# A change to a kernel

A Trainium2 kernel in raw Bass. Each change is traced through the code before it is run; then its result is given, and at the end why.

## The inputs

From the reference program:

~~~python
D_MODEL = 1024
BATCH = 1
SEQ = 256
DEPTH = 2
GRID_W = 64
CTX_LEN = 256
NORM_EPS = 1e-6
ROPE_THETA = 10000.0
Q_BLOCK = 128
GDN_HEADS = 8
GDN_DK = 64
GDN_DV = 64
GDN_CONV = 5
GDN_CHUNK = 64
GDN_QK_W = GDN_HEADS * GDN_DK
GDN_V_W = GDN_HEADS * GDN_DV
MLA_HEADS = 8
MLA_NOPE = 64
MLA_ROPE = 32
MLA_V = 64
MLA_Q_LORA = 256
MLA_KV_LORA = 128
NA_HEADS = 8
NA_DIM = 64
NA_WIN_H = 8
NA_WIN_W = 16
NA_W = NA_HEADS * NA_DIM
GQA_HEADS = 8
GQA_KV_HEADS = 2
GQA_DIM = 64
D_FF = -(-(8 * D_MODEL) // (3 * 256)) * 256
EVEN_SPLITS = (2 * GDN_QK_W + GDN_V_W, GDN_V_W, 2 * GDN_HEADS, 2 * GDN_HEADS, MLA_Q_LORA, MLA_KV_LORA, MLA_ROPE)
ODD_SPLITS = (NA_W, NA_W, NA_W, GQA_HEADS * GQA_DIM, GQA_KV_HEADS * GQA_DIM, GQA_KV_HEADS * GQA_DIM)
IN_EVEN = sum(EVEN_SPLITS)
IN_ODD = sum(ODD_SPLITS)
MIX_EVEN = GDN_V_W + MLA_HEADS * MLA_V
MIX_ODD = NA_W + GQA_HEADS * GQA_DIM
N_EVEN = (DEPTH + 1) // 2
N_ODD = DEPTH // 2
HEAD_DIM = 64
ATTN_WIDTH = D_MODEL // 2
KV_HEADS = 2
def setup_inputs(seed=0):
    out = dict(first_inputs(seed))
    for name, value in second_inputs(seed + 1).items():
        if name != "x":
            out[name + "_2"] = value
    return out
def setup_inputs(seed=0):
    import zlib
    import numpy as np
    out = dict(_drawn_inputs(seed))
    spreads = {}
    factors = {'mla_q_norm': 4.703,
     'mla_kv_norm': 2.98,
     'na_rpb': 12.351,
     'gqa_q_norm': 4.458,
     'gqa_k_norm': 4.477,
     'conv_ln_b_2': 4.665,
     'gdn_out_norm': 2.921}
    for name, (base, spread) in spreads.items():
        noise = np.random.default_rng([zlib.crc32(name.encode()), seed]).standard_normal(out[name].shape)
        drawn = base * np.exp(spread * noise) if base else spread * noise
        out[name] = jnp.asarray(drawn.astype(out[name].dtype))
    for name, factor in factors.items():
        out[name] = (out[name] * factor).astype(out[name].dtype)
    return out
~~~

## The kernel

This version passes the check below. Parts that the changes do not touch are left out, as marked.

~~~python
from contextlib import ExitStack
import concourse.bass as bass
from concourse import mybir
import numpy as np
F32 = mybir.dt.float32
I32 = mybir.dt.int32
ALU = mybir.AluOpType
ACT = mybir.ActivationFunctionType
AX = mybir.AxisListType.X
P = 128
D = 1024
KT = D // P
S = 256
T2 = 2 * S
GRID = 64
# ... lines 16 to 20 left out
HEADS = 8
# ... lines 22 to 27 left out
def columns(width, start=0):
    return [list(range(start + P * i, start + P * (i + 1))) for i in range(width // P)]
EVEN_ODD = [0, 2, 4, 6, 1, 3, 5, 7]
def even_in_columns():
    ab = [[2048 + 8 * i + h for i in range(4) for h in EVEN_ODD] + [-1] * 32 + list(range(2464, 2496)) + [-1] * 32]
    return columns(2048) + ab + columns(256, 2080) + columns(128, 2336)
# ... lines 34 to 36 left out
def pack_tiles(w, tiles, rows=None):
    rows = np.arange(w.shape[0]) if rows is None else rows
    out = []
    for t in tiles:
        t = np.array(t)
        b = np.zeros((len(rows), P), np.float32)
        b[:, t >= 0] = w[rows][:, t[t >= 0]]
        out.append(b.reshape(-1, P, P))
    return np.concatenate(out)
def pack_rows(w, tiles):
    b = pack_tiles(w, tiles)
# ... lines 48 to 51 left out
def weight_blocks(x):
    out = []
    mods = [pack_rows(x["w_mod"][i], columns(512, 512 * n)) for i in range(2) for n in range(12)]
    out += mods[:4]
    out.append(pack_tiles(x["w_in_even"][0], even_in_columns()))
    out += mods[4:]
    kv = x["mla_w_kv_up"][0]
    out.append(pack_tiles(x["mla_w_q_up"][0], [list(range(96 * h, 96 * h + 96)) + [-1] * 32 for h in range(HEADS)]))
    out.append(pack_tiles(kv, [[128 * h + i for h in (2 * j, 2 * j + 1) for i in range(64)] for j in range(4)]))
    out.append(pack_tiles(kv, [[128 * h + 64 + i for h in (2 * j, 2 * j + 1) for i in range(64)] for j in range(4)]))
    out.append(pack_tiles(x["w_out_even"][0], columns(D)))
    for i in range(2):
        if i == 1:
            w = x["w_in_odd"][0]
            out.append(pack_tiles(w, columns(512)))
            out.append(pack_tiles(w, paired(1536)))
            out.append(pack_tiles(w, columns(512, 512)))
            out.append(pack_tiles(w, columns(128, 2048)))
            out.append(pack_rows(w, columns(512, 1024)))
            out.append(pack_rows(w, columns(128, 2176)))
            rows = np.concatenate([np.arange(512)] + [np.array(t) for t in paired(512)])
            out.append(pack_tiles(x["w_out_odd"][0], columns(D), rows))
        out.append(interleaved(pack_tiles(x["w_ffn_gate"][i], columns(FF)), pack_tiles(x["w_ffn_up"][i], columns(FF)), KT))
        out.append(pack_tiles(x["w_ffn_down"][i], columns(D)))
# ... lines 76 to 87 stand in the diff
        pool = np.zeros((256, 256), np.float32)
        for g in range(4):
            pool[64 * g:64 * g + 64, 64 * g:64 * g + 64] = x["pool_w_2"][i, g]
        out.append(np.stack([pool[:P, :P], pool[P:, P:]]))
        rows = np.concatenate([np.array(t) for t in paired(0)] + [np.arange(512, 1024)])
        out.append(pack_tiles(x["w_out_2"][i], columns(D), rows))
        out.append(pack_tiles(x["w_up_2"][i], columns(FF2)))
        out.append(pack_tiles(x["w_down_2"][i], columns(D)))
        out.append(pack_tiles(x["ple_gate_2"][i], columns(D)))
        out.append(pack_tiles(x["ple_proj_2"][i], columns(D)))
# ... lines 98 to 112 left out
def constant_parts():
# ... lines 114 to 118 left out
    c["mirror"] = same & (i % CHUNK == CHUNK - 1 - j % CHUNK)
# ... lines 120 to 123 left out
    for d in range(2):
        for lv in range(6):
            b = 1 << lv
            lo, hi = (i, j) if d == 0 else (j, i)
            levels.append((i // (2 * b) == j // (2 * b)) & (lo % (2 * b) < b) & (hi % (2 * b) >= b))
# ... lines 129 to 147 left out
    col, kc = GRID - 1 - (q % GRID), np.arange(GRID)[None, :]
    start = np.clip(col - 8, 0, GRID - 16)
# ... lines 150 to 152 left out
    c["half_pi"] = np.full((P, 1), np.pi / 2)
    c["eps"] = np.full((P, 1), EPS)
    c["ln_eps"] = np.full((P, 1), LN_EPS)
# ... lines 156 to 162 left out
VECTOR_SIZES = {
    "cond": 16, "b_mod": 96, "g_pre_mix": 16, "g_post_mix": 16, "g_pre_ffn": 16, "g_post_ffn": 16,
    "gdn_conv": 60, "gdn_out_norm": 1, "mla_q_norm": 2, "mla_kv_norm": 1, "gqa_q_norm": 1, "gqa_k_norm": 1,
    "norm_mix_pre": 16, "conv_dw": 2 * 2 * CONV, "conv_b": 4, "conv_ln_g": 4, "conv_ln_b": 4, "pool_scale": 4,
    "norm_mix_post": 16, "norm_mlp_pre": 16, "norm_mlp_post": 16,
}
def vector_parts(x):
# ... lines 170 to 183 left out
    for n in ("norm_mix_pre", "conv_b", "conv_ln_g", "conv_ln_b", "pool_scale", "norm_mix_post", "norm_mlp_pre", "norm_mlp_post"):
        v[n] = cols(x[n + "_2"])
    return v
class Counter:
    def __init__(self, sem):
        self.sem, self.n = sem, 0
    def reserve(self, k):
        b = self.n
        self.n += k
        return b
def need(eng, deps):
    for sig, count in deps:
        if count > 0:
            eng.wait_ge(sig.sem, count)
class Plan:
    ENGINES = ("sync", "gpsimd", "scalar", "vector", "tensor")
    def __init__(self, nc, ctx, const_at, vector_at, n_blocks):
# ... lines 201 to 205 left out
        self.const = self.sbuf("constants", sum(n for _, n in const_at.values()))
        self.vec = self.sbuf("vector_params", sum(n for _, n in vector_at.values()))
        self.ring = self.sbuf("weight_ring", RING * CB * P).rearrange("p (r n) -> p r n", r=RING)
        self.psum = ctx.enter_context(nc.psum_tensor("banks", [P, 8, 512], F32))
        self.chunk_arrived = [self.counter(f"chunk_arrived_{i}") for i in range(RING)]
# ... lines 211 to 213 left out
        self.steps = {"vector": self.counter("vector_order"), "scalar": self.counter("scalar_order")}
    def sbuf(self, name, n, dt=F32):
        return self.ctx.enter_context(self.nc.sbuf_tensor(name, [P, n], dt))[:, :]
    def counter(self, name):
        if name not in self.counters:
            self.counters[name] = Counter(self.ctx.enter_context(self.nc.semaphore(name)))
        return self.counters[name]
# ... lines 221 to 228 left out
    def next_blocks(self, n, done):
# ... lines 230 to 241 left out
    def add(self, **programs):
        self.programs.append(programs)
# ... lines 244 to 251 left out
def matmul_stage(K, n_m, n_k, rhs, T, evac, deps, who=None, k_ready=None, rows=None, name="product", banks=(0, 1, 2, 3)):
    who = who or (lambda m: "scalar")
    made, out = K.counter("products"), {e: K.counter(f"taken_out_by_{e}") for e in ("scalar", "vector")}
    b = made.reserve(n_m)
    after = []
    for m in range(n_m):
        e = out[who(m)]
        after.append((e, e.reserve(1) + 1))
    first = [K.next_blocks(n_k, (made, b + m + 1)) for m in range(n_m)]
    nb = len(banks)
    def tensor(pe):
        need(pe, deps)
        for m in range(n_m):
            if m >= nb:
                need(pe, [after[m - nb]])
            lo, hi = rows(m) if rows else (0, P)
            for k in range(n_k):
                if m == 0 and k_ready:
                    need(pe, k_ready(k))
                K.arrived(pe, first[m] + k)
                mm = pe.matmul(K.psum[lo:hi, banks[m % nb], 0:T], K.block(first[m] + k)[:, lo:hi], rhs(k), start=(k == 0), stop=(k == n_k - 1))
            mm.then_inc(made.sem, 1)
    def taker(mine):
        def program(eng):
            for m in range(n_m):
                if who(m) == mine:
                    lo, hi = rows(m) if rows else (0, P)
                    eng.wait_ge(made.sem, b + m + 1)
                    evac(eng, m, K.psum[lo:hi, banks[m % nb], 0:T]).then_inc(out[mine].sem, 1)
        return program
    K.add(tensor=tensor, scalar=taker("scalar"), vector=taker("vector"))
    last = {}
    for sig, count in after:
        last[sig.sem.name if hasattr(sig.sem, "name") else id(sig)] = (sig, count)
    return list(last.values())
def token_stage(K, n_k, width, lhs, n_t, evac, deps, banks=(0, 1, 2, 3)):
    made, out = K.counter("products"), K.counter("taken_out_by_scalar")
    b, e = made.reserve(1), out.reserve(n_t)
    n = -(-width // P)
    first = K.next_blocks(n_k * n, (made, b + 1))
    def tensor(pe):
        need(pe, deps)
        for k in range(n_k):
            K.arrived(pe, first + k * n)
            for t in range(n_t):
                mm = pe.matmul(K.bank(banks[t], width), lhs(k, t), K.block(first + k * n, n)[:, 0:width], start=(k == 0), stop=(k == n_k - 1))
        mm.then_inc(made.sem, 1)
    def scalar(act):
        act.wait_ge(made.sem, b + 1)
        for t in range(n_t):
            evac(act, t, K.bank(banks[t], width)).then_inc(out.sem, 1)
    K.add(tensor=tensor, scalar=scalar)
    return [(out, e + n_t)]
def scale_stage(K, groups, T, lhs, scale, apply, deps, eps="eps", n_apply=None, src_ready=None):
# ... lines 306 to 309 left out
    def scalar(act):
        need(act, deps)
        i = 0
        for g, tiles in enumerate(groups):
            for t, src in enumerate(tiles):
# ... lines 315 to 318 left out
                act.activation(K.square[:, i % K.n_square, 0:T], src, ACT.Square).then_inc(squared.sem, 1)
# ... lines 320 to 323 left out
            act.activation(K.root[:, g % 2, 0:T], K.bank(4 + g % 2, T), ACT.Sqrt, bias=K.c(eps), scale=scale).then_inc(rooted.sem, 1)
# ... lines 325 to 340 left out
    K.add(scalar=scalar, tensor=tensor, vector=vector)
# ... lines 342 to 362 left out
    K.add(scalar=scalar)
# ... lines 364 to 377 left out
class Modulation:
    def __init__(self, K, layer, n, silu, mod, product_bank, turned_bank):
        self.K, self.layer, self.n, self.silu, self.mod = K, layer, n, silu, mod
# ... lines 381 to 393 left out
    def keep(self, act):
# ... lines 395 to 397 left out
        act.activation(self.row, self.K.bank(self.banks[0]), ACT.Copy).then_inc(self.sig[1].sem, 1)
# ... lines 399 to 403 left out
    def add(self, dve):
        need(dve, self.after(2))
        bias = self.K.v("b_mod").rearrange("p (l m) -> p l m", l=2)[:, self.layer, 4 * self.n:4 * self.n + 4]
        two = self.K.bank(self.banks[1]).rearrange("p (j c x) -> p j c x", j=4, c=2)[:, :, :, 0]
        dve.tensor_tensor(out=self.mod[:, self.layer, 4 * self.n:4 * self.n + 4, :], in0=two, in1=bc(bias, 2, 2), op=ALU.add).then_inc(self.sig[3].sem, 1)
# ... lines 409 to 426 left out
    K.add(tensor=tensor, scalar=scalar, vector=vector)
# ... lines 428 to 434 left out
    K.add(vector=vector)
    return [(sig, b + 1)]
def attention_stage(K, units, length, n_q, scale, q, k, values, bias, out, deps, buf, place="ident"):
# ... lines 438 to 443 left out
    def tensor(pe):
        need(pe, deps)
        def score(i):
# ... lines 447 to 449 left out
            ps = K.bank(i % 2, length)
# ... lines 451 to 477 left out
    def scalar(act):
        for i in range(n + 1):
            if i < n:
# ... lines 481 to 483 left out
                act.activation(prob[:, i % 2, 0:length], K.bank(i % 2, length), ACT.Exp, bias=small[:, 2 + i % 2:3 + i % 2], scale=scale).then_inc(probed.sem, 1)
            if i >= 1:
# ... lines 486 to 490 left out
                act.activation(probT[:, u % 2, 0:nk, t * P:t * P + P], K.bank(2 + j % 2, length).rearrange("p (k n) -> p k n", k=nk), ACT.Copy).then_inc(turned_out.sem, 1)
    def vector(dve):
        step = K.in_turn(dve, "vector")
        def normalise(u):
            dve.wait_ge(weighed.sem, we + u + 1)
            p = 64 * (u % 2)
            ps = K.bank(4 + u % 2, n_q * P)
            step(dve.reciprocal(rec[p:p + 64, 0:n_q * P], ps[64 - p:128 - p, :]))
            dve.tensor_tensor(out=out(u), in0=ps[p:p + 64, :], in1=rec[p:p + 64, 0:n_q * P], op=ALU.mult).then_inc(normed.sem, 1)
        for i in range(n + 4):
            if i < n:
# ... lines 502 to 505 left out
                dve.tensor_scalar(small[:, 2 + i % 2:3 + i % 2], small[:, i % 2:i % 2 + 1], -scale, None, ALU.mult).then_inc(maxed.sem, 1)
            if i >= 4 and (i - 4) % n_q == n_q - 1:
                normalise((i - 4) // n_q)
    K.add(tensor=tensor, scalar=scalar, vector=vector)
    return [(normed, no + units)]
def rope_stage(K, items, rot, T, deps, tmp):
    turned, done = K.counter("rotated"), K.counter("roped")
    n = len(items)
    b, e = turned.reserve(n), done.reserve(n)
    def tensor(pe):
        need(pe, deps)
        for i, (x, lo, hi, *_) in enumerate(items):
            if i >= 2:
                pe.wait_ge(done.sem, e + i - 1)
            pe.matmul(K.psum[lo:hi, 4 + i % 2, 0:T], rot[lo:hi, lo:hi], x, start=True, stop=True).then_inc(turned.sem, 1)
    def vector(dve):
        step = K.in_turn(dve, "vector")
        need(dve, deps)
        for i, (x, lo, hi, cos, sin, out) in enumerate(items):
# ... lines 525 to 528 left out
            ins.then_inc(done.sem, 1)
            if i < n - 1:
                dve.wait_ge(done.sem, e + i + 1)
    K.add(tensor=tensor, vector=vector)
    return [(done, e + n)]
def feed_forward(K, u, T, n_f, hidden, tmp, y, deps, k_ready):
    made, gated, mixed = K.counter("pairs"), K.counter("gated"), K.counter("hidden")
# ... lines 536 to 539 left out
    def tensor(pe):
        need(pe, deps)
        for i in range(2 * n_f):
            if i >= 4:
                pe.wait_ge(mixed.sem, h + i // 2 - 1)
# ... lines 545 to 550 left out
    def scalar(act):
        for f in range(n_f):
            act.wait_ge(made.sem, b + 2 * f + 1)
            if f >= 2:
                act.wait_ge(mixed.sem, h + f - 1)
            act.activation(tmp[:, f % 2, 0:T], K.bank(2 * f % 4, T), ACT.Silu).then_inc(gated.sem, 1)
    def vector(dve):
        for f in range(n_f):
            dve.wait_ge(gated.sem, g + f + 1)
            dve.wait_ge(made.sem, b + 2 * f + 2)
            dve.tensor_tensor(out=hidden[:, f, 0:T], in0=K.bank((2 * f + 1) % 4, T), in1=tmp[:, f % 2, 0:T], op=ALU.mult).then_inc(mixed.sem, 1)
    K.add(tensor=tensor, scalar=scalar, vector=vector)
# ... lines 563 to 582 left out
def gate_stage(K, u, rows2, kpe, G, deps, k_ready):
    made, out, at_act, at_dve, done = (K.counter(n) for n in ("gate_products", "gate_out", "gate_scalar", "gate_vector", "gates_ready"))
# ... lines 585 to 607 left out
    def vector(dve):
# ... lines 609 to 620 left out
        ins.then_inc(done.sem, 1)
    def scalar(act):
        step = K.in_turn(act, "scalar")
        act.wait_ge(made.sem, b + 2)
        act.activation(kpe[64:96, :], K.psum[64:96, 0, :], ACT.Copy).then_inc(out.sem, 1)
        act.activation(ea, rows2[:, 0:16], ACT.Exp).then_inc(at_act.sem, 1)
        act.wait_ge(at_dve.sem, sv + 1)
        act.activation(beta, ab[:, :, 16:32], ACT.Sigmoid).then_inc(at_act.sem, 1)
        step(act.activation(mag, x, ACT.Abs))
        act.activation(ex, mag, ACT.Exp, scale=-1.0).then_inc(at_act.sem, 1)
# ... lines 631 to 637 left out
    K.add(tensor=tensor, vector=vector, scalar=scalar)
    return [(out, o + 1), (done, rd + 1), (at_act, sa + 5)]
def turn_stage(K, src, dst, deps):
# ... lines 641 to 650 left out
    def scalar(act):
        for t in range(4):
            act.wait_ge(turned.sem, b + t + 1)
            act.activation(dst[:, t, :], K.bank(6 + t % 2), ACT.Copy).then_inc(out.sem, 1)
    K.add(tensor=tensor, scalar=scalar)
    return [(out, e + 4)]
def delta_unit(K, B, G, d, t, fill, adds, deps):
# ... lines 658 to 662 left out
    kb, kbe, kd, vb, kbT, QK, U, W, QD, new = (B[n] for n in ("kb", "kbe", "kd", "vb", "kbT", "QK", "U", "W", "QD", "new"))
# ... lines 664 to 759 left out
    def scalar(act):
# ... lines 761 to 767 left out
        act.activation(kbT.rearrange("p i n -> p (i n)"), K.bank(2), ACT.Copy).then_inc(sg["d_kbT_out"].sem, 1)
        if fill[2]:
            fill[2].keep(act)
        for lv in range(1, 6):
            for gr in range(2):
                hit(act, "d_prod", 2 * lv + gr + 1)
                act.activation(A[:, 4 * gr:4 * gr + 4, :], four(gr), ACT.Copy).then_inc(sg["d_prod_out"].sem, 1)
        hit(act, "d_uw")
        act.activation(U, K.bank(0), ACT.Copy)
        act.activation(W.rearrange("p i n -> p (i n)"), K.bank(1), ACT.Copy).then_inc(sg["d_uw_out"].sem, 1)
        if fill[3]:
            fill[3].keep(act)
    def vector(dve):
# ... lines 781 to 786 left out
        dve.tensor_tensor(out=nat(kb), in0=nat(ktok[:, t, :]), in1=coef(G["beta"][:, t, hh]), op=ALU.mult).then_inc(sg["d_kb"].sem, 1)
# ... lines 788 to 808 left out
        def mask(lv, gr):
# ... lines 810 to 850 left out
    K.add(tensor=tensor, scalar=scalar, vector=vector)
    return [(sg["d_o_out"], at["d_o_out"] + 1), (sg["d_uw_out"], at["d_uw_out"] + 1)]
def even_mixer(K, R, u, deps, k_ready, mod_pieces):
# ... lines 854 to 859 left out
    conv = [conv_area.get(2, S) for _ in range(2)]
# ... lines 861 to 883 left out
    def scalar(act):
        act.wait_ge(clear.sem, cb + 1)
        for m in range(17):
            if m < 12:
# ... lines 888 to 890 left out
                act.activation(pads[m % 2][:, :, 2:2 + S], K.bank(m % 4).rearrange("p (s n) -> p s n", s=2), ACT.Copy).then_inc(padded.sem, 1)
            if 1 <= m <= 12:
                act.wait_ge(convolved.sem, cv + m)
                act.activation(qkvT[:, m - 1, :].rearrange("p (s n) -> p s n", s=2), conv[(m - 1) % 2], ACT.Silu).then_inc(silued.sem, 1)
# ... lines 895 to 897 left out
    def vector(dve):
        step = K.in_turn(dve, "vector")
        for m in range(12):
# ... lines 901 to 903 left out
            x, o = pads[m % 2], conv[m % 2]
# ... lines 905 to 910 left out
    K.add(tensor=tensor, scalar=scalar, vector=vector, gpsimd=gpsimd)
    ready_qkv, ready_gate = [(silued, si + 12)], [(go, gb + 4)]
    ready_g = gate_stage(K, u, R.rows, kpe, G, ready_gate, lambda k: [])
    lora = matmul_stage(K, 3, KT, lambda k: u[:, k, :], T,
                        lambda e, m, ps: e.activation((qd[:, m, :] if m < 2 else kvd[:, 0, :]), ps, ACT.Copy), ready_g)
# ... lines 916 to 922 left out
    ga = Area(R.u, R.y, R.arena[:, 10240:], R.m[:, 2048:])
    B = {"mats": [ga.get(8, P) for _ in range(5)], "ktok": ga.get(4, 512), "vtok": ga.get(4, 512)}
    for n in ("kb", "kbe", "kd", "vb", "U", "new"):
        B[n] = ga.get(512)
    B["kbT"], B["W"], B["QD"] = ga.get(4, P), ga.get(4, P), ga.get(4, P)
    B["QK"] = ga.get(8, P)
# ... lines 929 to 935 left out
    zero = K.counter("states_cleared")
    z = zero.reserve(1)
# ... lines 938 to 942 left out
    K.add(gpsimd=clear_states)
# ... lines 944 to 966 left out
    ma = Area(R.u, R.y, R.arena)
    q, k = ma.get(8, T), ma.get(8, T)
    ma = Area(R.arena[:, 10240:], R.arena[:, 0:8192])
    values = ma.get(4, 8, P)
    buf = attention_buffers(K, ma)
    tmp = ma.get(2, T)
    filled, fb = K.counter("ones_filled"), None
    fb = filled.reserve(1)
    K.add(gpsimd=lambda pool: (need(pool, rk), pool.memset(values, 1.0).then_inc(filled.sem, 1)))
    mq = matmul_stage(K, HEADS, 2, lambda kk: qd[:, kk, :], T, lambda e, m, ps: e.activation(q[0:96, m, :], ps, ACT.Copy), rk + rq, rows=lambda m: (0, 96))
    def nope(e, m, ps):
        e.activation(k[0:64, 2 * m, :], ps[0:64, :], ACT.Copy)
        return e.activation(k[0:64, 2 * m + 1, :], ps[64:128, :], ACT.Copy)
    mk = matmul_stage(K, 4, 1, lambda kk: kvd[:, 0, :], T, nope, mq)
    def value(e, t, ps):
        v = ps.rearrange("p (i q n) -> p i q n", i=4, q=2)
        o = values[:, t].rearrange("p (i q) n -> p i q n", q=2)
        e.activation(o[:, :, 0, 0:64], v[:, :, 0, :], ACT.Copy)
        return e.activation(o[:, :, 1, 64:128], v[:, :, 1, :], ACT.Copy)
    mv = token_stage(K, 1, 512, lambda kk, t: kvd[:, 0, t * P:t * P + P], 4, value, mk + [(filled, fb + 1)])
    lat = slice(S, T2)
    items = [(q[0:96, h, lat], 0, 96, K.c("mla_cos")[0:96], K.c("mla_sin")[0:96], q[0:96, h, lat]) for h in range(HEADS)]
    items.append((kpe[64:96, lat], 64, 96, K.c("mla_cos")[64:96], K.c("mla_sin")[64:96], kpe[64:96, lat]))
    rr = rope_stage(K, items, K.c("rot_mla"), S, mv, tmp)
    spread, sb = K.counter("rotary_key_spread"), None
    sb = spread.reserve(1)
    K.add(vector=lambda dve: (need(dve, rr), dve.tensor_copy(k[64:96], bc(kpe[64:96, :], 1, 8)).then_inc(spread.sem, 1)))
    ready = rr + [(spread, sb + 1)] + mv + mk
    for c0, length in ((S, T2), (0, S)):
        ready = attention_stage(K, HEADS, length, 2, 96 ** -0.5,
                                lambda h, t, c0=c0: q[0:96, h, c0 + t * P:c0 + t * P + P], lambda h, n=length: k[0:96, h, 0:n],
                                lambda h, kt: values[:, kt, h, :], None,
                                lambda h, c0=c0: R.mix[64 * (h % 2):64 * (h % 2) + 64, 4 + h // 2, c0:c0 + S], ready, buf)
# ... lines 1000 to 1002 left out
def odd_mixer(K, R, u, deps, k_ready, table_ready):
    area = Area(R.arena, R.y)
    nq, gq, nk, gk = area.get(4, S), area.get(4, S), area.get(4, T2), area.get(1, T2)
    nv, gv = area.get(4, 8, P), area.get(4, 2, P)
    buf = attention_buffers(K, area)
    tmp = area.get(2, T2)
    lat = slice(S, T2)
    filled = K.counter("ones_filled")
    fb = filled.reserve(1)
    def fill(pool):
        need(pool, deps)
        pool.memset(nv, 1.0)
        pool.memset(gv, 1.0).then_inc(filled.sem, 1)
    K.add(gpsimd=fill)
    r = matmul_stage(K, 8, KT, lambda k: u[:, k, lat], S,
                     lambda e, m, ps: e.activation(nq[:, m, :] if m < 4 else gq[:, m - 4, :], ps, ACT.Copy), deps, k_ready=k_ready)
    r = matmul_stage(K, 5, KT, lambda k: u[:, k, :], T2,
                     lambda e, m, ps: e.activation(nk[:, m, :] if m < 4 else gk[:, 0, :], ps, ACT.Copy), r)
    def value(e, t, ps):
        v = ps.rearrange("p (i q n) -> p i q n", i=4, q=2)
        o = nv[:, t].rearrange("p (i q) n -> p i q n", q=2)
        e.activation(o[:, :, 0, 0:64], v[:, :, 0, :], ACT.Copy)
        return e.activation(o[:, :, 1, 64:128], v[:, :, 1, :], ACT.Copy)
    def group_value(e, t, ps):
        e.activation(gv[:, t, 0, 0:64], ps[:, 0:64], ACT.Copy)
        return e.activation(gv[:, t, 1, 64:128], ps[:, 64:128], ACT.Copy)
    tokens = lambda k, t: u[:, k, t * P:t * P + P]
    r = token_stage(K, KT, 512, tokens, 4, value, r + [(filled, fb + 1)])
    r = token_stage(K, KT, P, tokens, 4, group_value, r)
    def head_norm(x, gain):
        def apply(dve, g, rs, emit):
            emit(dve.scalar_tensor_tensor(out=x(g), in0=x(g), scalar=K.v(gain), in1=rs, op0=ALU.mult, op1=ALU.mult))
        return apply
    _, _, r = scale_stage(K, [[gq[:, g, :]] for g in range(4)], S, K.c("halves"), 1.0 / 64, head_norm(lambda g: gq[:, g, :], "gqa_q_norm"), r)
    _, _, r = scale_stage(K, [[gk[:, 0, :]]], T2, K.c("halves"), 1.0 / 64, head_norm(lambda g: gk[:, 0, :], "gqa_k_norm"), r)
    items = [(x, 0, P, K.c("gqa_cos"), K.c("gqa_sin"), x) for x in [gq[:, g, :] for g in range(4)] + [gk[:, 0, lat]]]
    r = rope_stage(K, items, K.c("rot_gqa"), S, r, tmp)
    table = R.table
# ... lines 1041 to 1069 stand in the diff
    ab, sb = a.reserve(1), b.reserve(1)
    ang, turns, quarter = R.angle, R.turns, R.quarter
    two_pi = 2 * np.pi
    c1 = 6.28125
    c2 = float(np.float32(np.round((two_pi - c1) * 2 ** 22) / 2 ** 22))
    c3 = float(np.float32(two_pi - c1 - c2))
    def vector(dve):
        need(dve, deps)
        step = K.in_turn(dve, "vector")
        step(dve.tensor_copy(ang, R.positions))
        step(dve.tensor_scalar(ang, ang, K.c("dsa_freq"), None, ALU.mult))
        step(dve.tensor_scalar(turns, ang, 1.0 / two_pi, 12582912.0, ALU.mult, ALU.add))
        step(dve.tensor_scalar(turns, turns, 12582912.0, None, ALU.subtract))
        for part in (c1, c2, c3):
            step(dve.scalar_tensor_tensor(out=ang, in0=turns, scalar=-part, in1=ang, op0=ALU.mult, op1=ALU.add))
        dve.tensor_scalar(ang, ang, 3.1415925, -3.1415925, ALU.min, ALU.max).then_inc(a.sem, 1)
    def scalar(act):
        act.wait_ge(a.sem, ab + 1)
        K.in_turn(act, "scalar")(act.activation(quarter, ang, ACT.Abs))
        act.activation(R.dsa_sin, ang, ACT.Sin)
        act.activation(R.dsa_cos, quarter, ACT.Sin, bias=K.c("half_pi"), scale=-1.0).then_inc(b.sem, 1)
    K.add(vector=vector, scalar=scalar)
    return [(b, sb + 1)]
def sparse_mixer(K, R, layer, u, deps, k_ready):
    area = Area(R.arena, R.y)
    q, kk, qi, ki = area.get(4, S), area.get(1, S), area.get(8, S), area.get(1, S)
    ga, gs = area.get(2, S), area.get(2, S)
    cpad = area.get(2, CONV - 1 + S)
    ppad = area.get(2, 16 + S)
    values, wi = area.get(2, 2, P), area.get(2, 16)
    buf = attention_buffers(K, area)
    tmp = area.get(2, S)
    mask = area.get(2, S)
    relu = area.get(2, S)
    work, top = area.get(S), area.get(8)
    acc, xc = area.get(2, S), area.get(2, S)
    sums = [area.get(2, 16 + S) for _ in range(4)]
    z = area.get(2, S)
    cleared = K.counter("pads_cleared")
    cb = cleared.reserve(1)
    def clear(pool):
        need(pool, deps)
        pool.memset(cpad[:, :, 0:CONV - 1], 0.0)
        pool.memset(ppad[:, :, 0:16], 0.0)
        for x in sums:
            pool.memset(x[:, :, 0:16], 0.0)
# ... lines 1116 to 1143 stand in the diff
            ins = dve.tensor_scalar(acc[:, m, :], cpad[:, m, 0:S], dw[:, layer, m, 0:1], col("conv_b", m), ALU.mult, ALU.add)
        step(ins)
        for j in range(1, CONV):
            for m in range(2):
                ins = dve.scalar_tensor_tensor(out=acc[:, m, :], in0=cpad[:, m, j:j + S], scalar=dw[:, layer, m, j:j + 1], in1=acc[:, m, :], op0=ALU.mult, op1=ALU.add)
            if j < CONV - 1:
                step(ins)
        ins.then_inc(conv.sem, 1)
        prev = ppad
        for n, s in enumerate(sums):
            w = 1 << n
            lo = 2 * w - 1
            step(dve.tensor_tensor(out=s[:, :, lo:], in0=prev[:, :, lo:], in1=prev[:, :, lo - w:16 + S - w], op=ALU.add))
            prev = s
        count = K.c("pool_count").rearrange("p (m n) -> p m n", m=2)
        for n, s in enumerate(sums):
            rows, m = slice(64 * (n % 2), 64 * (n % 2) + 64), n // 2
            ins = dve.tensor_tensor(out=z[rows, m, :], in0=s[rows, m, 16:], in1=count[rows, m, :], op=ALU.mult)
        step(ins)
        dve.tensor_tensor(out=z, in0=z, in1=ppad[:, :, 16:], op=ALU.subtract).then_inc(conv.sem, 1)
    K.add(vector=convolve)
    mean, centred = K.counter("channel_means"), K.counter("centred")
# ... lines 1166 to 1172 stand in the diff
    def centre(dve):
        dve.wait_ge(mean.sem, mb + 1)
        for m in range(2):
# ... lines 1176 to 1181 stand in the diff
        emit(ins)
    _, _, rc = scale_stage(K, [[xc[:, 0, :], xc[:, 1, :]]], S, K.c("ones"), 1.0 / 256, scaled, [(centred, xb + 1)], eps="ln_eps")
    act_done = K.counter("conv_activated")
    ad = act_done.reserve(1)
    def activate(act, after=rc):
        need(act, after)
        for m in range(2):
            ins = act.activation(xc[:, m, :], xc[:, m, :], ACT.Silu, bias=col("conv_ln_b", m), scale=col("conv_ln_g", m))
# ... lines 1190 to 1198 stand in the diff
    db, rb, ab, kb = dots.reserve(32), relued.reserve(32), added.reserve(32), masked.reserve(1)
    causal = K.c("causal").rearrange("p (t n) -> p t n", t=2)
    def dot_products(pe):
        need(pe, rr)
        for i in range(32):
            t, h = divmod(i, 16)
            p = 64 * (h % 2)
            if i >= 2:
                pe.wait_ge(relued.sem, rb + i - 1)
            pe.matmul(K.bank(i % 2, S), qi[p:p + 64, h // 2, t * P:t * P + P], ki[p:p + 64, 0, :], start=True, stop=True).then_inc(dots.sem, 1)
    def relus(act):
        for i in range(32):
            act.wait_ge(dots.sem, db + i + 1)
            if i >= 2:
                act.wait_ge(added.sem, ab + i - 1)
            act.activation(relu[:, i % 2, :], K.bank(i % 2, S), ACT.Relu).then_inc(relued.sem, 1)
    def select(dve):
        need(dve, rr)
        step = K.in_turn(dve, "vector")
        for t in range(2):
            for h in range(16):
                i = 16 * t + h
                dve.wait_ge(relued.sem, rb + i + 1)
                if h:
                    dve.wait_ge(added.sem, ab + i)
                    ins = dve.scalar_tensor_tensor(out=work, in0=relu[:, i % 2, :], scalar=wi[:, t, h:h + 1], in1=work, op0=ALU.mult, op1=ALU.add)
                else:
                    ins = dve.tensor_scalar(work, relu[:, i % 2, :], wi[:, t, h:h + 1], None, ALU.mult)
                ins.then_inc(added.sem, 1)
            dve.wait_ge(added.sem, ab + 16 * t + 16)
            step(dve.tensor_tensor(out=work, in0=work, in1=causal[:, t, :], op=ALU.add))
            for _ in range(TOPK // 8):
                step(dve.max(top, work))
                step(dve.match_replace(work, top, work, TAKEN))
            step(dve.tensor_scalar(mask[:, t, :], work, TAKEN / 2, NEG, ALU.is_gt, ALU.mult))
# ... lines 1234 to 1243 stand in the diff
def program(nc, weights, const, vectors, x, p_in, rows, rpb, positions, out, const_at, vector_at, n_blocks):
    with ExitStack() as ctx:
        K = Plan(nc, ctx, const_at, vector_at, n_blocks)
        R = Regions()
        h = K.sbuf("residual", KT * T2).rearrange("p (k n) -> p k n", k=KT)
        R.u, R.y, R.m = K.sbuf("normed", KT * T2), K.sbuf("branch", KT * T2), K.sbuf("mix", KT * T2)
        u, y, R.mix = (a.rearrange("p (k n) -> p k n", k=KT) for a in (R.u, R.y, R.m))
        R.arena = K.sbuf("arena", 10820 + 4096)
        K.n_square = 2
        K.square = K.sbuf("squares", 2 * T2).rearrange("p (i n) -> p i n", i=2)
        K.root = K.sbuf("roots", 2 * T2).rearrange("p (i n) -> p i n", i=2)
        K.inverse = K.sbuf("inverses", 2 * T2).rearrange("p (i n) -> p i n", i=2)
        K.small = K.sbuf("attention_small", 4)
# ... lines 1257 to 1259 left out
        R.rows = K.sbuf("decay_rows", 32)
        R.positions = K.sbuf("position_row", S, I32)
        gate = K.sbuf("gates", 64 * 11 + 16 + 128 + 64)
        ga = Area(gate)
        R.gate = {n: ga.get(4, 16) for n in ("x", "mag", "ex", "lg", "g", "beta")}
        R.gate["ea"] = ga.get(16)
        R.gate |= {n: ga.get(2, 4, 8) for n in ("gc", "egc", "ekd", "diff")}
        R.gate |= {"gl_raw": ga.get(2, 4, 16), "gl": ga.get(2, 8, 4)}
        loaded = K.counter("inputs_loaded")
        silued = K.counter("condition")
        lb = loaded.reserve(16 * 6)
        def load(act):
            for dst, src in ((K.const, const), (K.vec, vectors), (h.rearrange("p k n -> p (k n)"), x), (R.rows, rows.to_broadcast([P, 32])), (R.positions, positions.to_broadcast([P, S]))):
                act.dma_start(dst, src).then_inc(loaded.sem, 16)
        have = [(loaded, 16 * 5)]
        sb = silued.reserve(1)
# ... lines 1276 to 1281 left out
        K.add(scalar=load)
        K.add(scalar=condition)
        K.silu_ready = [(silued, sb + 1)]
        def gain_products(layer, slots):
            def todo(dve, step):
                for s in slots:
                    name, part = (("g_pre_mix", 1), ("g_post_mix", 2), ("g_pre_ffn", 4), ("g_post_ffn", 5))[s]
                    m = mod[:, layer, 8 * part:8 * part + 8, :]
                    g = bc(K.v(name)[:, 8 * layer:8 * layer + 8], 2, 2)
                    if s % 2 == 0:
                        step(dve.tensor_scalar(gains[:, layer, s], m, 1.0, None, ALU.add))
                        ins = dve.tensor_tensor(out=gains[:, layer, s], in0=gains[:, layer, s], in1=g, op=ALU.mult)
                    else:
                        ins = dve.tensor_tensor(out=gains[:, layer, s], in0=m, in1=g, op=ALU.mult)
                return ins
            return todo
        def gain(layer, s):
            return lambda k, hf: gains[:, layer, s, k, hf:hf + 1]
        def shift(layer, part):
            return lambda k, hf: mod[:, layer, 8 * part + k, hf:hf + 1]
        r = modulation_stage(K, [Modulation(K, 0, n, silu, mod, 4 + n % 2, 6 + n % 2) for n in range(4)])
        r = gain_stage(K, r + have, gain_products(0, (0,)))
        kr, r = modulated_norm(K, h, T2, 0, gain(0, 0), shift(0, 0), u, r)
        pieces = [lambda a, b, i=i, n=n: Modulation(K, i, n, silu, mod, a, b) for i, n in [(0, n) for n in range(4, 12)] + [(1, n) for n in range(12)]]
        r = even_mixer(K, R, u, r[:0], kr, pieces)
        rest = gain_stage(K, r, gain_products(0, (1, 2, 3)))
        rest = gain_stage(K, rest, gain_products(1, (0, 1, 2, 3)))
        r = r + rest
        r = matmul_stage(K, KT, KT, lambda k: R.mix[:, k, :], T2, lambda e, m, ps: e.activation(y[:, m, :], ps, ACT.Copy), r)
        r = residual(K, h, T2, 0, y, gain(0, 1), r)
# ... lines 1312 to 1333 stand in the diff
        r0 = r
        def load_p(act):
# ... lines 1336 to 1342 stand in the diff
        for layer in range(2):
            def plain(name, layer=layer):
                return lambda k, hf: K.v(name)[:, 8 * layer + k:8 * layer + k + 1]
            kr, _ = modulated_norm(K, h, S, S, plain("norm_mix_pre"), None, u2, r)
            r = sparse_mixer(K, R, layer, u2, r, kr)
            r = matmul_stage(K, KT, KT, lambda k: R.mix2[:, k, :], S, lambda e, m, ps: e.activation(y2[:, m, :], ps, ACT.Copy), r)
            r = residual(K, h, S, S, y2, plain("norm_mix_post"), r)
            kr, _ = modulated_norm(K, h, S, S, plain("norm_mlp_pre"), None, u2, r)
            hidden = R.arena[:, 0:FF2 // P * S].rearrange("p (k n) -> p k n", n=S)
            sqd = K.counter("hidden_squared")
            made = K.counter("taken_out_by_scalar")
            base = made.n
            r = matmul_stage(K, FF2 // P, KT, lambda k: u2[:, k, :], S, lambda e, m, ps: e.activation(hidden[:, m, :], ps, ACT.Relu), [], k_ready=kr)
            qb = sqd.reserve(FF2 // P)
# ... lines 1357 to 1361 left out
            r = matmul_stage(K, KT, FF2 // P, lambda k, hidden=hidden: hidden[:, k, :], S, lambda e, m, ps: e.activation(y2[:, m, :], ps, ACT.Copy), r,
                             k_ready=lambda k, qb=qb: [(sqd, qb + k + 1)])
            r = residual(K, h, S, S, y2, plain("norm_mlp_post"), r)
            r = matmul_stage(K, KT, KT, lambda k: lat[:, k, :], S, lambda e, m, ps: e.activation(y2[:, m, :], ps, ACT.Sigmoid), r)
            def embed(dve, m, ps):
                K.in_turn(dve, "vector")(dve.tensor_tensor(out=y2[:, m, :], in0=y2[:, m, :], in1=ps, op=ALU.mult))
                return dve.tensor_tensor(out=lat[:, m, :], in0=lat[:, m, :], in1=y2[:, m, :], op=ALU.add)
            r = matmul_stage(K, KT, 2, lambda k, layer=layer: pT[:, layer, k, :], S, embed, r + [(p_ready, pb + 16)], who=lambda m: "vector")
        stored = K.counter("stored")
        final = r
        def store(sp):
            need(sp, final)
            sp.dma_start(out, lat).then_inc(stored.sem, 16)
# ... lines 1375 to 1404 left out
def kernel(**inputs):
# ... lines 1406 to 1415 left out
    const = np.concatenate(list(parts.values()), 1)
# ... lines 1417 to 1419 left out
    tokens = np.concatenate([x["ctx"][0], x["x"][0]])
    xT = np.ascontiguousarray(tokens.T.reshape(KT, P, T2).transpose(1, 0, 2)).reshape(P, KT * T2)
    pT = np.ascontiguousarray(x["p_2"][:, 0].reshape(2, S, 2, P).transpose(3, 0, 2, 1))
    rows = np.concatenate([x["gdn_a_log"][0][:, EVEN_ODD].reshape(1, 16), x["gdn_dt_bias"][0][:, EVEN_ODD].reshape(1, 16)], 1)
    arrays = {"weights": weights, "const": const, "vectors": vectors, "tokens": xT, "ple": pT, "rows": np.ascontiguousarray(rows),
              "rpb": np.ascontiguousarray(x["na_rpb"][0]), "positions": np.ascontiguousarray(x["positions_2"])}
# ... lines 1426 to 1432 left out
~~~

## The check

Each version is built for the chip and then run in the instruction-level simulator with its race detector on. The run must end, and the outputs must be finite and agree with the reference within bounds. A version can fail by a data race, a semaphore race, a deadlock, NaN or inf, wrong values, a read of memory that it has not written, or a refusal by the build. The simulator fills memory that was never written with NaN and refuses most reads of bytes that still belong to an earlier tile. The race detector takes semaphore waits and drains, with what follows from them, as order. Queue order serves between TensorE's matmuls and transposes, except in the row-tile case below; on another engine it does not order a compute instruction's write after an earlier compute instruction's read, whatever the distance. It also counts as data races, when nothing orders them, two engines on one PSUM bank and 32-partition quadrant, reads included; two matmuls from different row tiles of one tiling mode into one bank and quadrant; and two Pool instructions in which different Q7 cores both read or both write the same 16 partitions, the cores being counted from each operand's start partition. A wait on an engine's compute instruction covers its earlier compute instructions. Most reads of SBUF or PSUM bytes last written under another tensor's name are refused, padding included.

## Change 1, to the kernel above

~~~diff
--- before.py
+++ after.py
@@ -76,12 +76,12 @@
     for i in range(2):
         w = x["w_in_2"][i]
         o = [0, 512, 640, 768, 1792, 1856, 1872, 2384]
+        out.append(pack_tiles(w, columns(512, o[6])))
+        out.append(pack_tiles(w, columns(256, o[7])))
         out.append(pack_tiles(w, paired(0)))
         out.append(pack_tiles(w, columns(128, o[1])))
         out.append(pack_tiles(w, columns(1024, o[3])))
         out.append(pack_tiles(w, [list(range(o[4], o[4] + 64)) * 2]))
-        out.append(pack_tiles(w, columns(512, o[6])))
-        out.append(pack_tiles(w, columns(256, o[7])))
         out.append(pack_rows(w, columns(128, o[2])))
         out.append(pack_rows(w, [list(range(o[5], o[5] + 16)) + [-1] * 112]))
         out.append(pack_tiles(x["conv_pw_2"][i], columns(256)))
@@ -1041,29 +1041,32 @@
     r = attention_stage(K, HEADS, T2, 2, 64 ** -0.5,
                         lambda h, t: nq[64 * (h % 2):64 * (h % 2) + 64, h // 2, t * P:t * P + P],
                         lambda h: nk[64 * (h % 2):64 * (h % 2) + 64, h // 2, :], lambda h, kt: nv[:, kt, h, :],
-                        lambda h, t: table[:, h, t, :], lambda h: R.mix[64 * (h % 2):64 * (h % 2) + 64, h // 2, lat], r + table_ready, buf, "mirror")
+                        lambda h, t: table[:, h, t, :], lambda h: R.mixed[64 * (h % 2):64 * (h % 2) + 64, h // 2, :], r + table_ready, buf, "mirror")
     return attention_stage(K, HEADS, T2, 2, 64 ** -0.5,
                            lambda h, t: gq[64 * (h % 2):64 * (h % 2) + 64, h // 2, t * P:t * P + P],
                            lambda h: gk[64 * (h % 2):64 * (h % 2) + 64, 0, :], lambda h, kt: gv[:, kt, h % 2, :],
-                           None, lambda h: R.mix[64 * (h % 2):64 * (h % 2) + 64, 4 + h // 2, lat], r, buf)
-def bias_table(K, R, rpb, deps):
-    loaded, done = K.counter("bias_loaded"), K.counter("bias_ready")
-    n = 4
-    lb, db = loaded.reserve(16 * n * 8), done.reserve(1)
-    table = R.table
+                           None, lambda h: R.mixed[64 * (h % 2):64 * (h % 2) + 64, 4 + h // 2, :], r, buf)
+def bias_load(K, R, rpb, deps):
+    loaded = K.counter("bias_loaded")
+    lb = loaded.reserve(16 * 4 * HEADS)
     def gpsimd(pool):
         need(pool, deps)
         for r in range(4):
             for h in range(HEADS):
                 src = bass.AP(rpb.tensor, rpb.offset + (h * 15 + 7 - r) * 31 + 15 - 63, [[1, 64], [31, 4], [1, 64]])
-                pool.dma_start(table[64 * (r % 2):64 * (r % 2) + 64, h, r // 2, :].rearrange("p (a b) -> p a b", a=4), src).then_inc(loaded.sem, 16)
+                pool.dma_start(R.table[64 * (r % 2):64 * (r % 2) + 64, h, r // 2, :].rearrange("p (a b) -> p a b", a=4), src).then_inc(loaded.sem, 16)
+    K.add(gpsimd=gpsimd)
+    return [(loaded, lb + 16 * 4 * HEADS)]
+def bias_window(K, R, deps):
+    done = K.counter("bias_ready")
+    db = done.reserve(1)
     def vector(dve):
-        dve.wait_ge(loaded.sem, lb + 16 * n * 8)
+        need(dve, deps)
         step = K.in_turn(dve, "vector")
-        flat = table.rearrange("p h t (r c) -> p (h t r) c", c=64)
+        flat = R.table.rearrange("p h t (r c) -> p (h t r) c", c=64)
         step(dve.scalar_tensor_tensor(out=flat, in0=flat, scalar=8.0, in1=bc(K.c("window"), 1, 64), op0=ALU.mult, op1=ALU.mult))
         dve.tensor_tensor(out=flat, in0=flat, in1=bc(K.c("outside"), 1, 64), op=ALU.add).then_inc(done.sem, 1)
-    K.add(gpsimd=gpsimd, vector=vector)
+    K.add(vector=vector)
     return [(done, db + 1)]
 def position_tables(K, R, deps):
     a, b = K.counter("angles"), K.counter("sines")
@@ -1116,28 +1119,25 @@
         pool.memset(values, 1.0).then_inc(cleared.sem, 1)
     K.add(gpsimd=clear)
     def take(e, m, ps):
-        if m < 14:
-            o = q[:, m, :] if m < 4 else kk[:, 0, :] if m < 5 else qi[:, m - 5, :] if m < 13 else ki[:, 0, :]
-            return e.activation(o, ps, ACT.Copy)
-        if m < 16:
-            return e.activation(ga[:, m - 14, :], ps, ACT.Copy)
-        if m < 18:
-            return e.activation(gs[:, m - 16, :], ps, ACT.Sigmoid)
-        return e.activation(ppad[:, m - 18, 16:], ps, ACT.Copy)
+        if m < 2:
+            return e.activation(ga[:, m, :], ps, ACT.Copy)
+        if m < 4:
+            return e.activation(gs[:, m - 2, :], ps, ACT.Sigmoid)
+        if m < 6:
+            return e.activation(ppad[:, m - 4, 16:], ps, ACT.Copy)
+        m -= 6
+        o = q[:, m, :] if m < 4 else kk[:, 0, :] if m < 5 else qi[:, m - 5, :] if m < 13 else ki[:, 0, :]
+        return e.activation(o, ps, ACT.Copy)
+    out = K.counter("taken_out_by_scalar")
+    r_conv = [(out, out.n + 6)]
     r = matmul_stage(K, 20, KT, lambda k: u[:, k, 0:S], S, take, deps + [(cleared, cb + 1)], k_ready=k_ready)
-    tokens = lambda k, t: u[:, k, t * P:t * P + P]
-    def value(e, t, ps):
-        e.activation(values[:, t, 0, 0:64], ps[:, 0:64], ACT.Copy)
-        return e.activation(values[:, t, 1, 64:128], ps[:, 64:128], ACT.Copy)
-    r = token_stage(K, KT, P, tokens, 2, value, r)
-    r = token_stage(K, KT, 16, tokens, 2, lambda e, t, ps: e.activation(wi[:, t, :], ps, ACT.Copy, scale=1.0 / 32), r)
     conv, cd = K.counter("conv_steps"), None
     cd = conv.reserve(2)
     dw = K.v("conv_dw").rearrange("p (l m j) -> p l m j", l=2, m=2)
     def col(name, m, n=2):
         return K.v(name)[:, layer * n + m:layer * n + m + 1]
     def convolve(dve):
-        need(dve, r)
+        need(dve, r_conv)
         step = K.in_turn(dve, "vector")
         step(dve.tensor_tensor(out=cpad[:, :, CONV - 1:], in0=ga, in1=gs, op=ALU.mult))
         for m in range(2):
@@ -1166,7 +1166,6 @@
     mb, xb = mean.reserve(1), centred.reserve(1)
     def mean_product(pe):
         pe.wait_ge(conv.sem, cd + 1)
-        need(pe, r)
         for m in range(2):
             mm = pe.matmul(K.bank(6, S), K.c("ones"), acc[:, m, :], start=(m == 0), stop=(m == 1))
         mm.then_inc(mean.sem, 1)
@@ -1176,6 +1175,12 @@
             ins = dve.scalar_tensor_tensor(out=xc[:, m, :], in0=K.bank(6, S), scalar=-1.0 / 256, in1=acc[:, m, :], op0=ALU.mult, op1=ALU.add)
         ins.then_inc(centred.sem, 1)
     K.add(tensor=mean_product, vector=centre)
+    tokens = lambda k, t: u[:, k, t * P:t * P + P]
+    def value(e, t, ps):
+        e.activation(values[:, t, 0, 0:64], ps[:, 0:64], ACT.Copy)
+        return e.activation(values[:, t, 1, 64:128], ps[:, 64:128], ACT.Copy)
+    r = token_stage(K, KT, P, tokens, 2, value, r)
+    r = token_stage(K, KT, 16, tokens, 2, lambda e, t, ps: e.activation(wi[:, t, :], ps, ACT.Copy, scale=1.0 / 32), r)
     def scaled(dve, g, rs, emit):
         for m in range(2):
             ins = dve.tensor_tensor(out=xc[:, m, :], in0=xc[:, m, :], in1=rs, op=ALU.mult)
@@ -1190,9 +1195,6 @@
         ins.then_inc(act_done.sem, 1)
     K.add(scalar=activate)
     mix = R.mix2
-    rc = matmul_stage(K, 2, 2, lambda k: xc[:, k, :], S, lambda e, m, ps: e.activation(mix[:, 4 + m, :], ps, ACT.Copy), [(act_done, ad + 1)] + rc)
-    for g in range(2):
-        rc = matmul_stage(K, 1, 1, lambda k, g=g: z[:, g, :], S, lambda e, m, ps, g=g: e.activation(mix[:, 6 + g, :], ps, ACT.Copy, scale=col("pool_scale", g)), rc + [(conv, cd + 2)])
     items = [(x, 0, P, R.dsa_cos, R.dsa_sin, x) for x in [q[:, i, :] for i in range(4)] + [kk[:, 0, :]] + [qi[:, i, :] for i in range(8)] + [ki[:, 0, :]]]
     rr = rope_stage(K, items, K.c("rot_dsa"), S, r + rc + R.positions_ready, tmp)
     dots, relued, added, masked = (K.counter(n) for n in ("index_dots", "index_relu", "index_added", "index_masked"))
@@ -1234,10 +1236,13 @@
             step(dve.tensor_tensor(out=mask[:, t, :], in0=mask[:, t, :], in1=causal[:, t, :], op=ALU.add)) if t == 0 else \
                 dve.tensor_tensor(out=mask[:, t, :], in0=mask[:, t, :], in1=causal[:, t, :], op=ALU.add).then_inc(masked.sem, 1)
     K.add(tensor=dot_products, scalar=relus, vector=select)
+    rc = matmul_stage(K, 2, 2, lambda k: xc[:, k, :], S, lambda e, m, ps: e.activation(mix[:, 4 + m, :], ps, ACT.Copy), [(act_done, ad + 1), (relued, rb + 32)] + rc)
+    for g in range(2):
+        rc = matmul_stage(K, 1, 1, lambda k, g=g: z[:, g, :], S, lambda e, m, ps, g=g: e.activation(mix[:, 6 + g, :], ps, ACT.Copy, scale=col("pool_scale", g)), rc + [(conv, cd + 2)])
     ra = attention_stage(K, HEADS, S, 2, 64 ** -0.5,
                          lambda h, t: q[64 * (h % 2):64 * (h % 2) + 64, h // 2, t * P:t * P + P],
                          lambda h: kk[64 * (h % 2):64 * (h % 2) + 64, 0, :], lambda h, kt: values[:, kt, h % 2, :],
-                         lambda h, t: mask[:, t, :], lambda h: mix[64 * (h % 2):64 * (h % 2) + 64, h // 2, :], [(masked, kb + 1)] + rr, buf)
+                         lambda h, t: mask[:, t, :], lambda h: mix[64 * (h % 2):64 * (h % 2) + 64, h // 2, :], [(masked, kb + 1)] + rr + rc, buf)
     return ra + rc
 class Regions:
     pass
@@ -1312,22 +1317,28 @@
         for layer in range(2):
             T, lo = (T2, 0) if layer == 0 else (S, S)
             if layer == 1:
-                R.table = R.arena[:, 10820:10820 + 4096].rearrange("p (h t n) -> p h t n", h=HEADS, t=2)
-                table_ready = bias_table(K, R, rpb, r)
                 kr, _ = modulated_norm(K, h, T2, 0, gain(1, 0), shift(1, 0), u, r)
                 full = R.arena
                 R.arena = full[:, 0:10820]
-                r = odd_mixer(K, R, u, [], kr, table_ready)
+                R.mixed = full[:, 10820:10820 + KT * S].rearrange("p (k n) -> p k n", k=KT)
+                r = odd_mixer(K, R, u, r, kr, table_ready)
                 R.arena = full
-                r = matmul_stage(K, KT, KT, lambda k: R.mix[:, k, S:T2], S, lambda e, m, ps: e.activation(y[:, m, 0:S], ps, ACT.Copy), r)
+                r = matmul_stage(K, KT, KT, lambda k: R.mixed[:, k, :], S, lambda e, m, ps: e.activation(y[:, m, 0:S], ps, ACT.Copy), r)
                 r = residual(K, h, S, S, y, gain(1, 1), r)
             kr, _ = modulated_norm(K, h, T, lo, gain(layer, 2), shift(layer, 3), u, r)
             fa = Area(R.arena)
             hidden, tmp = fa.get(22, T), fa.get(2, T)
+            if layer == 0:
+                R.table = R.m.rearrange("p (h t n) -> p h t n", h=HEADS, t=2)
+                table_loaded = bias_load(K, R, rpb, r)
+            else:
+                R.angle, R.turns, R.quarter, R.dsa_sin, R.dsa_cos = (R.m[:, 2048 + S * i:2048 + S * i + S] for i in range(5))
+                R.positions_ready = position_tables(K, R, r)
             r = feed_forward(K, u, T, FF // P, hidden, tmp, y, [], kr)
+            if layer == 0:
+                table_ready = bias_window(K, R, table_loaded)
             r = residual(K, h, T, lo, y, gain(layer, 3), r)
         lat = h[:, :, S:T2]
-        R.angle, R.turns, R.quarter, R.dsa_sin, R.dsa_cos = (R.m[:, 2048 + S * i:2048 + S * i + S] for i in range(5))
         pT = R.u[:, KT * S:KT * S + 4 * S].rearrange("p (l k n) -> p l k n", l=2, k=2)
         p_ready = K.counter("ple_loaded")
         pb = p_ready.reserve(16)
@@ -1336,7 +1347,6 @@
             need(act, r0)
             act.dma_start(pT, p_in).then_inc(p_ready.sem, 16)
         K.add(scalar=load_p)
-        R.positions_ready = position_tables(K, R, r)
         u2 = R.u[:, 0:KT * S].rearrange("p (k n) -> p k n", k=KT)
         y2 = R.y[:, 0:KT * S].rearrange("p (k n) -> p k n", k=KT)
         R.mix2 = R.m[:, 0:KT * S].rearrange("p (k n) -> p k n", k=KT)
~~~

### Trace

1. The hunks in order.
 - `weight_blocks`: the two convolution/pool column groups (`o[6]`, `o[7]`) move ahead of q, k, index q and index k.
 - `odd_mixer` and the bias code: attention outputs go to `R.mixed`. `bias_table` splits into `bias_load` (Pool DMAs, `bias_loaded`) and `bias_window` (vector, `bias_ready`).
 - `sparse_mixer` front: `take` is renumbered, `convolve` waits on `r_conv`, and the two token stages move below `centre`.
 - `mean_product` loses `need(pe, r)` (bank 6).
 - The conv and pool products (banks 0, 1) move behind `dot_products`, with `(relued, rb + 32)` added; attention deps gain `rc`.
 - `program`: `R.table` moves from the arena to `R.m`, loading moves into layer 0, `odd_mixer` gets `r`, `R.mixed` is arena columns 10820 to 12868, and `position_tables` moves before the layer 1 feed-forward.

2. Weight order. The packed order is 4 tiles from 1872, 2 from 2384, then 4 + 1 + 8 + 1: 20 tiles. The consumer is `matmul_stage(K, 20, KT, ...)`. In `take`, m=0,1 go to `ga`, m=2,3 to `gs` with Sigmoid and m=4,5 to `ppad[:, m - 4, 16:]`. After `m -= 6`, m=6 gives `q[:, 0]`, m=10 gives `kk`, m=11 gives `qi[:, 0]`, and m=19 becomes 13, which is `ki`. The `o[2]` rows follow, then the `o[5]` rows, then `conv_pw_2` and the pool blocks. The calls to `next_blocks` keep that order: 20 products, token 128, token 16, conv pair, two pools. The block total is unchanged, so later chunk alignment is unchanged.

3. Does `r_conv` name the right count? `r_conv = [(out, out.n + 6)]` is formed before `matmul_stage` reserves. The stage's `e.reserve(1) + 1` gives out.n+1 for m=0, out.n+6 for m=5 and out.n+20 for m=19. Only scalar increments this semaphore, in order. At +6 all of `ga`, `gs` and `ppad[:, :, 16:]` are written. The zeroed left parts come from Pool; PE waited `(cleared, cb + 1)` before the first product, so the wait reaches vector through `products` and the evacuation. Closed.

4. Does `convolve` overwrite something still in use, now that it starts early? It writes `cpad`, `acc`, `sums` and `z`, all in arena or `R.y`. The last users of those bytes are in earlier stages, covered by `deps`, which PE needs before product 0. The remaining takes write `q`, `kk`, `qi` and `ki`, which are separate `area.get` pieces. The normalisation's earlier vector reads of `K.inverse` precede `u`, and product 0 waits for `k_ready(k)` for k=0..7, so they too precede out.n+1.

5. `mean_product` waits only `conv.sem, cd + 1`. It reads `acc`, finished at that increment, and writes bank 6. The 20 products use banks 0 to 3, token stages 0 and 1, the scale stage 4. In the second layer, the previous reader of bank 6 is `centre`, whose `centred` increment precedes the end of the previous layer. No unretired reader of bank 6 appears.

6. Can the queue order deadlock? PE: 20 products, mean, token 128, token 16, channel-square products. Scalar: 20 takes, token takes, squares, root, `activate`. Vector: convolve (needs take 6), centre (needs mean), scaled. PE stops at mean until vector finishes the first convolution part, which needs only take 6, already ahead of everything on scalar. Token products then need take 20. Each edge points backwards, so no cycle exists. Ring releases follow `products` in the same order.

7. Scale stage and rope. Rope deps are `r + rc + R.positions_ready`. Here `r` is the second token stage's scalar count, covering all takes. `rc` is now the scale stage's return, and its apply follows the scalar Sqrt that reads bank 4. Rope's PE write to bank 4 is therefore ordered after that read. Dots need `rr`, and rope's PE waited `r`, so banks 0 and 1 have been emptied of token results.

8. The moved products. Dots i=30 and 31 write banks 0 and 1, with row tiles at partitions 0 and 64. Conv products then write 0 and 1 using all 128 rows. Is the bank free? The dep `(relued, rb + 32)` comes after the ReLU of i=31 and covers i=30, and the matmuls themselves. This closes both the scalar read and the row-tile question. `xc` is ready by `act_done`. Pool g=0 waits for the conv evacuation plus `cd + 2`, so `z` is complete; g=1 waits for g=0's evacuation before reusing bank 0. Attention deps contain `rc`, so its first score in bank 0 follows the last pool read. The scalar queue has `relus` before these evacuations, and PE has dots before the products, so neither waits on the other backwards.

9. `mix[:, 4..7]` lies in `R.m[:, 1024:2048]`; attention writes `mix[:, 0..3]`. The sines start at column 2048 + 768. The mixer returns `ra + rc`, covering both halves before the output product.

10. Table in `R.m`: 8·2·256 = 4096 columns, exactly KT·T2. `bias_load` takes `r` after the first residual. The last reader of `R.mix` is the even output product on PE; its evacuation feeds that residual. MLA writes to columns 2048 up, and earlier scratch there, come before it. The feed-forward uses `R.arena` columns 0 to 12288, plus `u` and `y`, not `R.m`. Thirty-two DMAs at 16 make 512, and the returned count is `lb + 16 * 4 * HEADS` = lb+512: the full count, as the Trainium skill's DMA page demands before data is taken as landed.

11. `bias_window` waits `table_loaded`, steps once, then adds and increments `bias_ready`. Its place on vector after the feed-forward blocks nobody it depends on: Pool needs only the older `r`. The odd attention takes `r + table_ready`. Late lookup of `R.table` in the closures is harmless, because it is assigned once and before `table = R.table` in layer 1.

12. The removed Pool wait. Formerly the load's `need(pool, r)` came before the odd mixer's `fill`. Now `fill` does `need(pool, deps)` with deps `r`, the layer 0 residual result. Thus `pool.memset(nv, 1.0)` follows the feed-forward and residual reads in arena and `R.y`. Had `[]` stayed, this would have raced; the argument `r` closes it.

13. `R.mixed` starts at 10820, outside the reduced arena `full[:, 0:10820]`, and ends at 12868 of 14916. Layer 0 used up to 12288; those accesses precede `r`. Its closures look it up late, but it is assigned once. NA heads fill k=0..3 and GQA heads k=4..7, 64 rows each, 256 columns each, so the output product reads only written bytes. Row packing still matches tile index k.

14. `position_tables` at layer 1 writes `R.m[:, 2048:3328]`, where table heads 4 to 6 lay. Its deps `r` come after the odd residual, hence after all table reads on PE. The odd output product reads `R.mixed`, not `R.m`. The scalar part waits `a.sem` from vector, which waits only `r`; both precede the feed-forward on their queues. Nothing writes these columns before rope reads `dsa_sin` and `dsa_cos`; `mix2` ends at 2048.

15. Weighing. The riskiest new accesses are the early convolution, closed by `out.n + 6` together with `cleared` through PE, and the conv products in the dots' banks, closed by `(relued, rb + 32)`. The relocated table is closed by the residual's `r` on both sides. `next_blocks`, `in_turn` and parts of the scale stage are left out, so a small doubt stays. No fault emerges from the printed lines; a pass is forecast.

Verdict before the run: it passes the check (chance of passing: 90 in 100).

### Result

The version passed the check.

## Why change 1 passed

A near version failed with a data race:

~~~text
RaceCondition: Single-core race (core 0)
WRITE(arena) without proper synchronization with prior op WRITE(arena) which is Pool instruction #42, but this WRITE is only synchronized with Pool instructions through #9.
Prior Instruction I-588 :  PL Memset out=[dt.float32@arena_set+4608:[[14916, 128], [1, 4096]]] mode=Const constant=1065353216 
Current Instruction I-4362 : DVE TensorTensor wait:S[pairs]>=20 out=[dt.float32@arena_set+4608:[[14916, 128], [1, 512]]] in=[dt.float32@banks_set+1536:[[4096, 128], [1, 512]], dt.float32@arena_set+11776:[[14916, 128], [1, 512]]] op=AluOpType.mult  update:S[hidden]++1
~~~

From that version to this one:

~~~diff
--- before.py
+++ after.py
@@ -1322,5 +1322,5 @@
                 R.arena = full[:, 0:10820]
                 R.mixed = full[:, 10820:10820 + KT * S].rearrange("p (k n) -> p k n", k=KT)
-                r = odd_mixer(K, R, u, [], kr, table_ready)
+                r = odd_mixer(K, R, u, r, kr, table_ready)
                 R.arena = full
                 r = matmul_stage(K, KT, KT, lambda k: R.mixed[:, k, :], S, lambda e, m, ps: e.activation(y[:, m, 0:S], ps, ACT.Copy), r)
~~~

The place most easily broken is the Pool `fill` in `odd_mixer`. Before the change, `bias_table` sat in layer 1 and its `need(pool, r)` preceded `fill` on the Pool queue, so `fill` could be given `[]`. `bias_load` now waits on an `r` from before the layer 0 feed-forward. Only the argument in `odd_mixer(K, R, u, r, kr, table_ready)` makes `need(pool, deps)` hold `pool.memset(nv, 1.0)` until the layer 0 final residual.

The near version passed `[]`, and its message names the pair. The Pool Memset at arena+4608 spans 4096 columns. That is `nv`, since nq, gq, nk and gk take 1024 + 1024 + 2048 + 512 = 4608. The vector TensorTensor is the layer 0 `hidden` write for f=9: 9·512 = 4608, its wait `pairs >= 20` is 2·9+2, and its input at 11776 is `tmp[:, 1]`. Nothing ordered the two; the write was synchronised with Pool only through #9, while the memset is #42.

The deciding rule comes from the check as stated and from the message: accesses by two engines to the same bytes, at least one of them a write, need order from semaphore waits or drains, with what follows from them. The Trainium skill's overview likewise calls unsynchronised concurrent access to one memory a real hazard.

On a chip. No chip run of this version is shown, and a pass in the simulator leaves that open.

The trace in hindsight. The forecast was right. Step 12 decided it: it traced the lost Pool wait and said "Had `[]` stayed, this would have raced", which the near version's message confirms on `nv` at arena+4608. One sentence is false: step 13 says that layer 0 used the arena only up to 12288. That is the feed-forward's extent. The even mixer takes `R.arena[:, 10240:]`, and its pieces in `B` total 14848 columns against 8192 in `R.u` and `R.y` and 2048 in `R.m[:, 2048:]`, so they reach past 12288. Those accesses also precede `r`, so the conclusion for `R.mixed` stands. Steps 2 and 6 lean on the left-out body of `next_blocks`, step 7 on left-out parts of the scale stage, and step 14 on left-out score lines for the claim that the table is read on PE. The pass settles these doubts for the simulator only. Step 15 ranks the early convolution and the dots' banks as riskiest and omits the Pool fill, although step 12 had closed it with the right line.

To carry over. When a load or other waiting block is moved earlier on a queue, list the later instructions on that engine which relied on its wait, and check that each still comes behind a wait or drain that covers the last users of the bytes it writes.
